# A change to a kernel

A Trainium2 kernel in raw Bass. Each change is traced through the code before it is run; then its result is given, and at the end why.

## The inputs

From the reference program:

~~~python
D_MODEL = 1024
BATCH = 1
SEQ = 512
DEPTH = 1
DEC_BATCH = 8
DEC_SEQ = 8
PAST_LEN = 4096
PAGE_SIZE = 128
POOL_WIDTH = D_MODEL // 2
POOL_WINDOWS = (2, 4, 8, 16)
N_POOL_GROUPS = len(POOL_WINDOWS)
POOL_GROUP = POOL_WIDTH // N_POOL_GROUPS
POOL_HIST = max(POOL_WINDOWS) - 1
N_HEADS = 8
HEAD_DIM = 64
ATTN_WIDTH = N_HEADS * HEAD_DIM
MOBA_BLOCK = 256
MOBA_TOPK = 3
Q_BLOCK = 128
ATTN_SCALE = HEAD_DIM ** -0.5
MIX_IN = POOL_WIDTH + 3 * ATTN_WIDTH
MIX_WIDTH = POOL_WIDTH + ATTN_WIDTH
N_GROUPS = 4
EXPERTS_PER_GROUP = 8
N_EXPERTS = N_GROUPS * EXPERTS_PER_GROUP
EXPERT_TOPK = 2
D_FF_EXPERT = D_MODEL // 2
ROW_BLOCK = 128
EPS = 1e-6
kernel_name = 'hymba_pool_moba_hmoe_step'
_drawn_inputs = setup_inputs
def setup_inputs(seed: int = 0) -> dict:
    key = jax.random.key(seed)
    ks = jax.random.split(key, 32)
    f32 = jnp.float32
    D = D_MODEL
    n_pages = PAST_LEN // PAGE_SIZE
    n_used = DEC_BATCH * n_pages
    n_phys = n_used + max(1, n_used // 4)
    def nrm(k, shape, scale):
        return jax.random.normal(k, shape, f32) * scale
    return {
        'x_prompt': nrm(ks[0], (BATCH, SEQ, D), 1.0),
        'x_sample': nrm(ks[1], (DEC_BATCH, DEC_SEQ, D), 1.0),
        'cache_k': nrm(ks[2], (DEPTH, n_phys, PAGE_SIZE, N_HEADS, HEAD_DIM), 1.0),
        'cache_v': nrm(ks[3], (DEPTH, n_phys, PAGE_SIZE, N_HEADS, HEAD_DIM), 1.0),
        'state_pool': nrm(ks[4], (DEPTH, DEC_BATCH, POOL_HIST, POOL_WIDTH), 1.0),
        'page_table': jax.random.permutation(ks[5], n_phys)[:n_used].reshape(DEC_BATCH, n_pages).astype(jnp.int32),
        'c_prompt': nrm(ks[6], (BATCH, D), 1.0),
        'c_sample': nrm(ks[7], (DEC_BATCH, D), 1.0),
        'w_ada': nrm(ks[8], (DEPTH, D, 6 * D), 0.5 * D ** -0.5),
        'b_ada': nrm(ks[9], (DEPTH, 6 * D), 0.01),
        'g_attn_norm': 1.0 + nrm(ks[10], (DEPTH, D), 0.02),
        'w_in': nrm(ks[11], (DEPTH, D, MIX_IN), D ** -0.5),
        'g_q': 1.0 + nrm(ks[12], (DEPTH, HEAD_DIM), 0.02),
        'g_k': 1.0 + nrm(ks[13], (DEPTH, HEAD_DIM), 0.02),
        'w_pool': nrm(ks[14], (DEPTH, N_POOL_GROUPS, POOL_GROUP, POOL_GROUP), POOL_GROUP ** -0.5),
        'pool_scale': 1.0 + nrm(ks[15], (DEPTH, POOL_WIDTH), 0.02),
        'w_out': nrm(ks[16], (DEPTH, MIX_WIDTH, D), MIX_WIDTH ** -0.5),
        'g_ffn_norm': 1.0 + nrm(ks[17], (DEPTH, D), 0.02),
        'w_group': nrm(ks[18], (DEPTH, D, N_GROUPS), D ** -0.5),
        'b_group': nrm(ks[19], (DEPTH, N_GROUPS), 0.01),
        'w_expert': nrm(ks[20], (DEPTH, D, N_EXPERTS), D ** -0.5),
        'b_expert': nrm(ks[21], (DEPTH, N_EXPERTS), 0.01),
        'w_gate': nrm(ks[22], (DEPTH, N_EXPERTS, D, D_FF_EXPERT), D ** -0.5),
        'w_up': nrm(ks[23], (DEPTH, N_EXPERTS, D, D_FF_EXPERT), D ** -0.5),
        'w_down': nrm(ks[24], (DEPTH, N_EXPERTS, D_FF_EXPERT, D), D_FF_EXPERT ** -0.5),
    }
def setup_inputs(seed=0):
    import zlib
    import numpy as np
    out = dict(_drawn_inputs(seed))
    spreads = {}
    factors = {'cache_v': 3.164,
     'b_ada': 3.716,
     'g_attn_norm': 2.992,
     'g_q': 8.0,
     'g_k': 2.809,
     'pool_scale': 8.0,
     'g_ffn_norm': 5.665,
     'b_group': 8.0,
     'b_expert': 31.433}
    for name, (base, spread) in spreads.items():
        noise = np.random.default_rng([zlib.crc32(name.encode()), seed]).standard_normal(out[name].shape)
        drawn = base * np.exp(spread * noise) if base else spread * noise
        out[name] = jnp.asarray(drawn.astype(out[name].dtype))
    for name, factor in factors.items():
        out[name] = (out[name] * factor).astype(out[name].dtype)
    return out
~~~

## The kernel

This version passes the check below. Parts that the changes do not touch are left out, as marked.

~~~python
import concourse.bass as bass
from concourse import mybir
from contextlib import ExitStack
import numpy as np
D = 1024
NP, NB, NQ = 512, 8, 8
NS = NB * NQ
NT = NP + NS
KT = D // 128
NSEQ = 1 + NB
PW, AW, HD, NH = 512, 512, 64, 8
HIST = 15
PAST, PAGE, BLK, TOPK = 4096, 128, 256, 3
NBLK = PAST // BLK
CH = 512
NCH = PAST // CH
PPC = CH // PAGE
NE, FF = 32, 512
RB = 64
MAXBLK = NE + 2 * NT // RB
NOV = MAXBLK - NE
TT = (NT + 127) // 128
EPS = 1e-6
OFF = -1e30
U = 4096
US = HIST + NQ
UW = HIST + NP + NB * US
def const_layout():
# ... lines 29 to 35 stand in the diff
    return out, at
def build_kernel(nc, d, o):
    f32, i32, u32 = mybir.dt.float32, mybir.dt.int32, mybir.dt.uint32
    ALU, ACT, AX = mybir.AluOpType, mybir.ActivationFunctionType, mybir.AxisListType
    ds = bass.ds
    ctx = ExitStack()
    with ctx:
        def sb(name, shape, dt=f32):
            return ctx.enter_context(nc.sbuf_tensor(name, shape, dt))
        def sem(name):
            return ctx.enter_context(nc.semaphore(name))
        ring = sb("ring", [128, 6 * U])
        wbuf = sb("wbuf", [128, U])
        xP = wbuf[:, :].rearrange("p (k t) -> p k t", k=KT)
        uxr = sb("uxr", [128, 4 * UW])
# ... lines 51 to 53 left out
        hP, hS = sb("hP", [128, KT, NP]), sb("hS", [128, KT, NS])
        mP, mS = hP, hS
        qP, kP = sb("qP", [128, 4, NP]), sb("kP", [128, 4, NP])
        vP = sb("vP", [128, NP // 128, AW])
# ... lines 58 to 60 left out
        big = sb("big", [128, PAST + 128 + 33 * 64])
        L = big[:, 0:PAST + 128]
# ... lines 63 to 67 left out
        C = {n: cst[:, a:a + w] for n, (a, w) in CL.items()}
        ones = sb("ones", [128, 128])
        cT = big[:, 6150:6150 + KT * NSEQ]
        tblS = sb("tblS", [128, 2, MAXBLK + 3], u32)
# ... lines 72 to 81 left out
        top8, topf = sb("top8", [128, 8]), sb("topf", [128, 8])
# ... lines 83 to 90 left out
        zr, halves = uxr[:, 2176:2176 + NT], uxr[:, 2176 + NT:2212 + NT]
        late_parts = [part[:, 256:512], mS[:, 0:4, :].rearrange("p k t -> p (k t)")]
        wpool = hP[:, 4, :].rearrange("p (g n) -> p g n", g=4)
        hist = big[:, 5640:5640 + 4 * NB * HIST].rearrange("p (g b t) -> p g b t", g=4, b=NB)
        tails = vP[:, :, :].rearrange("p a b -> p (a b)")[:, 2 * UW:2 * UW + 4 * NSEQ * HIST]
# ... lines 96 to 102 stand in the diff
        sumS, rS = kP[:, 1, 0:NS], kP[:, 1, NS:2 * NS]
        rms2 = sb("rms2", [128, 4])
        zst = [big[:, i * 512:(i + 1) * 512] for i in range(2)]
        B = [ctx.enter_context(nc.psum_tensor(f"bank{i}", [128, 512], f32)) for i in range(8)]
# ... lines 107 to 115 stand in the diff
            "wo_full0", "wo_full1", "mixP", "mixS", "mixS_copied", "mixS_turned", "res1", "res1S", "squared2",
# ... lines 117 to 128 stand in the diff
        y_scat = [sem(f"y_scattered{i}") for i in range(2)]
        e_full = [[sem(f"e_full{p}{i}") for i in range(3)] for p in range(2)]
        slot = [ring[:, i * U:(i + 1) * U].rearrange("p (k n) -> p k n", k=KT) for i in range(6)]
        kslot = [ring[:, i * 2048:(i + 1) * 2048].rearrange("p (g j s) -> p g j s", g=PPC, j=4) for i in range(8)]
        vslot = [ring[:, i * 2048:(i + 1) * 2048].rearrange("p (g n) -> p g n", g=PPC) for i in range(8)]
        wo = [ring[:, (4 + i) * U:(5 + i) * U].rearrange("p (k n) -> p k n", k=4) for i in range(2)]
        eslot = [[ring[:, (3 * p + i) * U:(3 * p + i + 1) * U] for i in range(3)] for p in range(2)]
        def chain(eng, sm, start=0):
            n = [0]
            def then(ins):
                n[0] += 1
                ins.then_inc(sm, 1)
                eng.wait_ge(sm, start + n[0])
# ... lines 142 to 151 left out
        at = [0]
# ... lines 153 to 170 left out
        wts = sb("wts", [128, 2, TT])
# ... lines 172 to 177 left out
        pos, ost, bno, far, blk_ = (cut(TT * 2) for _ in range(5))
        ovt = ri[:, 0:NOV * 32]
        ovn = hP[:, 0:2, :].rearrange("p k t -> p (k t)")[:, 0:NOV * 32]
        prod = ri[:, 576:576 + TT * 2 * 32]
        past = ri[:, 1400:1400 + TT * 2 * 8]
        ti = ri[:, 1024:1024 + 300].bitcast(u32)
        gidx = ti[:, 0:TT * 8].rearrange("p (t n) -> p t n", t=TT)
# ... lines 185 to 192 stand in the diff
        def mo(n):
# ... lines 194 to 196 left out
            return big[:, a:a + n]
        Xg = [mo(512) for _ in range(2)]
        XT = [mo(512) for _ in range(2)]
        gs = [mo(256) for _ in range(2)]
        aa = [mo(256) for _ in range(2)]
        aT = [mo(256) for _ in range(2)]
# ... lines 203 to 208 stand in the diff
            return nc.values_load_multi_w_load_instructions(
                ap, engines=(mybir.EngineType.SP,), min_val=0, max_val=d["v"].shape[0] - 1,
                skip_runtime_bounds_check_because="a page table names pages of the pool")[1]
# ... lines 212 to 218 stand in the diff
                   (2, "q", 3): 5, (2, "v", 0): 6, (2, "v", 5): 7}
        block = ctx.enter_context(nc.Block())
        @block.sync
        def _(sp):
            sp.sem_inc(s["kv_used"], 8)
            sp.dma_start(cT.rearrange("p (k s) -> p k s", s=NSEQ), d["cT"].rearrange("(k p) s -> p k s", p=128)).then_inc(s["small"], 16)
            sp.dma_start(gcols[:, :], d["gcols"]).then_inc(s["small"], 16)
            sp.dma_start(pages[:, :], d["pages"]).then_inc(s["small"], 16)
            sp.dma_start(cst[:, :], d["consts"]).then_inc(s["small"], 16)
            sp.dma_start(wbuf[:, :], d["xP"]).then_inc(s["x_in"], 16)
# ... lines 229 to 241 stand in the diff
                    return
# ... lines 243 to 246 left out
                    sp.wait_ge(s["zP"], 4)
# ... lines 248 to 254 stand in the diff
                for c in range(NCH):
                    at_ = chunk_pages(c)
                    late_ada(16 * b + c)
                    if b == 0 and c in (0, 2):
                        sp.wait_ge(s["ada_part"], 1 + c // 2)
# ... lines 260 to 284 left out
            def load_expert(e, p, blk=None):
                for i, w in enumerate((wg, wu, wd)):
                    if blk is not None:
                        sp.wait_ge(s[("gate_done", "gate_up", "down")[i]], blk + 1)
                    sp.dma_start(eslot[p][i], w[ds(e, 1), :, :].rearrange("a q n -> (a q) n")).then_inc(e_full[p][i], 16)
            for i, w in enumerate((wg, wu, wd)):
                sp.wait_ge(s["kv_used"], 8 + 2 * NCH * NB - NCH + 2 * i + 2)
                sp.dma_start(eslot[0][i], w[0]).then_inc(e_full[0][i], 16)
            sp.wait_ge(s["kv_used"], 8 + 2 * NCH * NB)
            sp.dma_start(eslot[1][0], wg[1]).then_inc(e_full[1][0], 16)
            sp.wait_ge(s["mixP"], 2 * KT)
# ... lines 296 to 301 stand in the diff
            sp.wait_ge(s["count_ready"], 1)
            n_pair = sp.value_load(nint[0:1, 0:1], min_val=NE // 2, max_val=MAXBLK // 2)
            with sp.Fori(0, n_pair - (NE // 2 - 1)) as i:
# ... lines 305 to 315 stand in the diff
                    a = 2 * (k * NT + 128 * t)
                    sp.dma_start(yb[t][k][0:r, :], y2[a:a + 2 * r, :].rearrange("(p h) n -> p (h n)", h=2))\
                        .then_inc(y_back[t], 16)
            yT = o["yT"].rearrange("(k p) t -> p k t", p=128)
            for t in range(TT - 1):
                sp.wait_ge(s["final"], KT * (t + 1))
# ... lines 322 to 327 stand in the diff
            pool.memset(ones[:, :], 1.0).then_inc(s["zeroed"], 1)
            pool.wait_ge(s["zeroed"], 1)
            pool.memset(scT[:, :], 0.0).then_inc(s["zeroed"], 1)
            pool.wait_ge(s["zeroed"], 2)
            pool.memset(vS[64:128, :], 0.0).then_inc(s["zeroed"], 1)
            pool.wait_ge(s["zeroed"], 3)
# ... lines 334 to 343 stand in the diff
            pool.wait_ge(s["zS_out"], 4)
            tv = tails.rearrange("p (g b t) -> p g b t", g=4, b=NSEQ)
            for g in range(4):
                pool.tensor_copy(tv[:, g, 1:NSEQ, :], uxs[:, g, :, NQ:US]).then_inc(s["tails_staged"], 1)
            pool.tensor_copy(tv[:, :, 0, :], uX[:, :, NP:NP + HIST]).then_inc(s["tails_staged"], 1)
            pool.wait_ge(s["tails_staged"], 5)
            for g in range(4):
                src = uX[:, g, :]
                for a in range(g + 1):
# ... lines 353 to 355 left out
                    if a == 0 and g:
# ... lines 357 to 367 stand in the diff
                                        bounds_check=2 * NT - 1, oob_is_err=False).then_inc(gathered[p], 16)
            def stage(dst, column, at):
                pool.sem_inc(s["settle"], 1)
                pool.tensor_copy(dst, column).then_inc(s["list_staged"], 1)
                pool.wait_ge(s["list_staged"], at)
            pool.memset(Xg[0], 0.0).then_inc(s["list_cleared"], 1)
            pool.memset(Xg[1], 0.0).then_inc(s["list_cleared"], 1)
            pool.wait_ge(s["listed_rows"], 1)
            pool.wait_ge(s["list_cleared"], 2)
            for n in range(3):
                if n == 2:
                    pool.wait_ge(s["x_turned"], 1)
                stage(gix[n % 2][:, :], tblS[:, 0, n:n + 1], n + 1)
# ... lines 381 to 402 stand in the diff
                act.activation(sq[:, k, NP:NT], xS[:, k, :], ACT.Square).then_inc(sq_s, 1)
            act.wait_ge(sum_s, 2)
            act.activation(rstd[:, 0:NP], B[4][:, :], ACT.Sqrt, scale=1.0 / D, bias=C["eps"])
            act.activation(rstd[:, NP:NT], B[5][:, 0:NS], ACT.Sqrt, scale=1.0 / D, bias=C["eps"]).then_inc(root_s, 1)
# ... lines 407 to 433 left out
        hsq = [vP[:, 0, 0:256], vP[:, 1, 0:256]] + [vP[:, m, :] for m in range(4)]
# ... lines 435 to 449 left out
        after = dict(zip(points[:-1], points[1:]))
# ... lines 451 to 461 left out
        def _(act):
# ... lines 463 to 467 left out
            for u in range(4):
                act.wait_ge(s["ada_part"], u + 1)
                act.activation((part[:, :], part2)[u % 2], B[u % 2][:, :], ACT.Copy).then_inc(s["ada_copied"], 1)
            norm_shift(act, s["h_scaled"], s["h_ready"], 0)
            def head_square(i):
                x = pieces[i][0]
                act.activation(hsq[i][:, 0:x.shape[1]], x, ACT.Square).then_inc(s["hsq"], 1)
            def head_root(i):
                w = pieces[i][0].shape[1]
                act.wait_ge(s["hsum"], i + 1)
# ... lines 478 to 484 stand in the diff
            head_root(1)
            act.wait_ge(s["normed"], 2)
            act.dma_start(o["kT"].rearrange("(j p) t -> p j t", p=128)[:, :, NP:NT], kS[:, :, :]).then_inc(s["stored"], 16)
            act.dma_start(o["v"][NP:NT, :], vS[0:NS, :]).then_inc(s["stored"], 16)
            def act_batch(b, extra):
                act.wait_ge(s["o_sum"], b + 1)
                for c in range(NCH):
# ... lines 492 to 494 left out
                    for n in range(2):
                        ins = act.activation(unused[2 * (c % 4) + n], B[c % 2][:, BLK * n:BLK * (n + 1)], ACT.Copy,
# ... lines 497 to 529 left out
                act.sem_inc(s["settle"], 1)
# ... lines 531 to 649 left out
            n_pair = act.value_load(nint[0:1, 0:1], min_val=NE // 2, max_val=MAXBLK // 2)
# ... lines 651 to 668 left out
        def _(dve):
# ... lines 670 to 701 left out
                dve.scalar_tensor_tensor(x, x, (gq, gk)[which], r, ALU.mult, ALU.mult).then_inc(s["normed"], 1)
# ... lines 703 to 710 left out
            def dve_batch(b, extra):
# ... lines 712 to 714 left out
                for h in range(2):
                    ins = dve.tensor_scalar(qst[64 * h:64 * h + 64, :, NQ * h:NQ * h + NQ],
# ... lines 717 to 725 left out
                for c in range(NCH):
# ... lines 727 to 731 left out
                    ins = dve.tensor_reduce(bmax[:, 2 * c:2 * c + 2], L[:, CH * c:CH * (c + 1)].rearrange("p (n k) -> p n k", n=2),
# ... lines 733 to 737 left out
                dve.sem_inc(s["settle"], 1)
                then2(dve.max(top8[:, :], gsum[:, :]))
                dve.sem_inc(s["settle"], 1)
# ... lines 741 to 767 left out
                then(dve.tensor_tensor(start, src[:, HIST:HIST + 16], C["share"][:, 16 * g:16 * g + 16], ALU.mult))
# ... lines 769 to 832 left out
                    dve.tensor_tensor(spread.rearrange("p (t n) -> p t n", t=4), C["ident"].unsqueeze(1).to_broadcast([128, 4, 128]),
                                      rms2[:, :].unsqueeze(2).to_broadcast([128, 4, 128]), ALU.mult).then_inc(s["rms_spread"], 1)
# ... lines 835 to 844 left out
            then(dve.tensor_tensor(halves, C["ident"][:, 0:36], C["ident"][:, 64:100], ALU.add))
# ... lines 846 to 875 left out
            for t in range(TT):
                ins = dve.max(gtop[:, t, :], lg8[:, t, :])
            then(ins)
            for t in range(TT):
                ins = dve.max_index(gidx[:, t, :], gtop[:, t, :], lg8[:, t, :])
# ... lines 881 to 884 left out
            then(dve.tensor_tensor(goh, C["iota"][:, 0:4].unsqueeze(1).to_broadcast([128, TT, 4]),
                                   gif.unsqueeze(2).to_broadcast([128, TT, 4]), ALU.is_equal))
# ... lines 887 to 890 left out
            for t in range(TT):
                ins = dve.max(etop[:, t, :], ein[:, t, :])
            then(ins)
            for t in range(TT):
                ins = dve.max_index(eidx[:, t, :], etop[:, t, :], ein[:, t, :])
# ... lines 896 to 901 left out
            then(dve.tensor_tensor(hotv, C["iota"][:, 0:NE].unsqueeze(1).to_broadcast([128, 2 * TT, 32]),
                                   ek.unsqueeze(2).to_broadcast([128, 2 * TT, 32]), ALU.is_equal))
            h4 = hot.rearrange("p (t k e) -> p t k e", t=TT, k=2)
            then(dve.tensor_tensor(hotm, h4[:, :, 0, :], h4[:, :, 1, :], ALU.add))
            then(dve.tensor_tensor(hotm, hotm, C["valid"].unsqueeze(2).to_broadcast([128, TT, 32]), ALU.mult))
# ... lines 907 to 929 left out
            then(dve.scalar_tensor_tensor(pos, bno, -float(RB), pos, ALU.mult, ALU.add))
# ... lines 931 to 933 left out
            then(dve.tensor_tensor(ost, ost, far, ALU.mult))
# ... lines 935 to 949 stand in the diff
            then(dve.tensor_reduce(oveif[0:1, :], nv, AX.X, ALU.add))
            then(dve.tensor_scalar(oveif[0:1, :], oveif[0:1, :], float(NE - 1), None, ALU.min))
# ... lines 952 to 984 stand in the diff
                dve.wait_ge(s["weighted"], t + 1)
                dve.scalar_tensor_tensor(yc[t % 2][0:r, :], yb[t][1][0:r, :], wts[0:r, 1, t:t + 1], yc[t % 2][0:r, :],
                                         ALU.mult, ALU.add).then_inc(s["combined"], 1)
            combine(0)
            for t in range(TT):
                if t < TT - 1:
                    combine(t + 1)
                for f in range(2):
                    dve.wait_ge(s["c_turned"], 2 * t + f + 1)
                    bank = B[2 * (t % 2) + f]
# ... lines 995 to 1009 left out
        def _(pe):
# ... lines 1011 to 1019 left out
            pe.sem_inc(s["y_out"], 2)
# ... lines 1021 to 1023 left out
            def ada_part(bank, w):
# ... lines 1025 to 1027 left out
                last.then_inc(s["ada_part"], 1)
            def columns(u):
                pe.wait_ge(s["ada_copied"], u + 1)
                pe.wait_ge(s["ada_done"], u + 1)
                for c in range(4):
                    last = pe.matmul(B[2 + u % 2][:, NSEQ * c:NSEQ * (c + 1)], (part[:, :], part2)[u % 2][:, 128 * c:128 * c + 128],
# ... lines 1034 to 1040 stand in the diff
            columns(3)
# ... lines 1042 to 1048 stand in the diff
                                         start=k == 0, stop=k == KT - 1)
                last.then_inc(s["zS"], 1)
# ... lines 1051 to 1068 left out
            def pe_batch(b, extra):
# ... lines 1070 to 1118 left out
                pe.transpose(B[2][:, 256:384], On, C["ident"]).then_inc(s["oT"], 1)
            pe.wait_ge(s["h_ready"], KT)
            for b in range(4):
                def tiles(kind, c):
                    if (b, kind, c) in cols_at:
                        j = cols_at[b, kind, c]
                        pe.wait_ge(s["ada_copied"], 4 + 2 * j + 2)
                        for i in range(4):
                            last = pe.matmul(B[7][:, NSEQ * i:NSEQ * (i + 1)], late_parts[i // 2][:, 128 * (i % 2):128 * (i % 2) + 128],
                                             C["sel"], start=True, stop=True)
# ... lines 1129 to 1135 stand in the diff
                        ada_part(B[7], slot[late_slot[j]])
                    if (b, kind, c) in sum_at:
# ... lines 1138 to 1141 left out
                    if b == 3 and kind == "v" and 2 <= c < 6:
                        g = c - 2
                        if g == 0:
                            pe.wait_ge(s["pooled"], 4)
# ... lines 1146 to 1279 left out
            def tok(k, t):
# ... lines 1281 to 1290 left out
            pe.wait_ge(s["hot"], 1)
# ... lines 1292 to 1351 stand in the diff
    c = np.zeros((128, width), np.float32)
    def put(name, a):
        at, w = lay[name]
        c[:a.shape[0], at:at + w] = a.reshape(a.shape[0], -1)
# ... lines 1356 to 1371 left out
    nbias = np.where(ok, slope[:, :, None] * (si[None, None] - q[:, :, None]), OFF)
    put("newbias", np.where(live[:, None, None], nbias, 0.0))
    put("iota", np.tile(np.arange(64), (128, 1)))
    t = np.arange(16)
# ... lines 1376 to 1387 stand in the diff
def kernel(**inputs):
# ... lines 1389 to 1408 left out
        "w_ada": units(a["w_ada"][0]), "w_in": units(a["w_in"][0]), "w_out": tiles(a["w_out"][0].reshape(2, 512, D)), "w_pool": a["w_pool"][0],
# ... lines 1410 to 1428 left out
~~~

## The check

Each version is built for the chip and then run in the instruction-level simulator with its race detector on. The run must end, and the outputs must be finite and agree with the reference within bounds. A version can fail by a data race, a semaphore race, a deadlock, NaN or inf, wrong values, a read of memory that it has not written, or a refusal by the build. The simulator fills memory that was never written with NaN and refuses most reads of bytes that still belong to an earlier tile. The race detector takes semaphore waits and drains, with what follows from them, as order. Queue order serves between TensorE's matmuls and transposes, except in the row-tile case below; on another engine it does not order a compute instruction's write after an earlier compute instruction's read, whatever the distance. It also counts as data races, when nothing orders them, two engines on one PSUM bank and 32-partition quadrant, reads included; two matmuls from different row tiles of one tiling mode into one bank and quadrant; and two Pool instructions in which different Q7 cores both read or both write the same 16 partitions, the cores being counted from each operand's start partition. A wait on an engine's compute instruction covers its earlier compute instructions. Most reads of SBUF or PSUM bytes last written under another tensor's name are refused, padding included.

## Change 1, to the kernel above

~~~diff
--- before.py
+++ after.py
@@ -29,7 +29,7 @@
     at, out = 0, {}
     for name, width in (("ident", 128), ("sel", NSEQ), ("heads", 128), ("before", 128), ("causal", NP),
                         ("jbias", BLK), ("blockoff", NBLK), ("newbias", NB * NS), ("iota", 64),
-                        ("share", 4 * 16), ("valid", TT), ("payload", TT * 4), ("thr", 9),
+                        ("share", 4 * 16), ("valid", TT), ("payload", TT * 2), ("thr", 9),
                         ("slopes", NH), ("eps", 1), ("two", NOV // 2), ("ovid", NOV), ("half", 1), ("dump", 1)):
         out[name] = (at, width)
         at += width
@@ -96,7 +96,7 @@
         win1, win2 = (vP[:, :, :].rearrange("p a b -> p (a b)")[:, i * UW:(i + 1) * UW] for i in range(2))
         part2 = big[:, 5 * 1024:5 * 1024 + 512]
         zoS = big[:, 9 * 512:10 * 512]
-        addS = [big[:, (20 + i) * 256:(21 + i) * 256] for i in range(2)]
+        addS = [big[:, (8 + i) * 256:(9 + i) * 256] for i in range(2)]
         sqt = [qP[:, i, :] for i in range(2)]
         sqa, spread = qP[:, 2, :], qP[:, 3, :]
         sqS = kP[:, 0, :].rearrange("p (k t) -> p k t", k=KT)
@@ -107,9 +107,9 @@
         h2d = nc.dram_tensor("h2d", (2 * NT, 512), f32, kind="Internal").ap()
         y2 = nc.dram_tensor("y2", (4 * NT, 512), f32, kind="Internal").ap()
         s = {n: sem(n) for n in (
-            "small", "x_in", "late_in", "wpool_in", "zeroed", "silu", "ada_part", "ada_copied", "ada_cols",
+            "small", "x_in", "filled", "wpool_in", "zeroed", "silu", "ada_part", "ada_copied", "ada_cols",
             "ada_done", "squared", "sums", "rooted", "h_scaled", "h_ready", "zP", "zS", "zS_copied", "zS_turned", "zP_out", "zS_out",
-            "hist_placed", "tails_staged", "hsq", "hsum", "hroot", "normed", "pooled", "ypool", "ypool_out",
+            "placed", "tails_staged", "hsq", "hsum", "hroot", "normed", "pooled", "ypool", "ypool_out",
             "q_staged", "new_scored", "new_out", "kv_used", "s_out", "g_summed", "exp_bias", "probs", "turned", "turned_out",
             "newT", "newT_out", "o_sum", "rinv_ready", "o_scaled", "oT", "oT_out", "w2_full", "x_back",
             "p_scores", "p_logits", "p_neg", "p_exp", "p_prob", "p_turned", "p_turned_out", "p_out", "p_valued", "p_stored",
@@ -117,12 +117,10 @@
             "sq_summed", "sums2", "rooted2", "rms_spread", "rms_out", "sqS_done", "sumS_ready", "sumS_out", "rootS", "h2S_ready",
             "routeS", "routeS_copied", "route_scoresS", "h_scaled2", "h2_ready", "h2_turn",
             "h2_out", "h2_stored", "route_parts", "route_copied", "route_scores", "g_exp_in", "g_exp", "hot", "ranked", "listed", "lists_summed",
-            "listed_rows", "list_staged", "list_cleared", "x_turned", "xT_ready", "gate_done", "gate_up", "count_ready", "silu_ready", "act_ready", "a_turned",
+            "listed_rows", "weights_listed", "weights_summed", "last_spread", "list_staged", "list_cleared", "x_turned", "xT_ready", "gate_done", "gate_up", "count_ready", "silu_ready", "act_ready", "a_turned",
             "aT_ready", "down", "y_out", "weighted", "combined", "c_turned", "final", "stored",
             "dve", "choice", "sum_ready", "pool", "settle")}
-        w_full = [sem(f"w_full{i}") for i in range(4)]
-        win_full = [sem(f"win_full{i}") for i in range(4)]
-        ada_full = {i: sem(f"ada_full{i}") for i in (4, 5)}
+        slot_full = [sem(f"slot_full{i}") for i in range(6)]
         kv_full = [sem(f"kv_full{i}") for i in range(8)]
         gathered = [sem(f"gathered{i}") for i in range(2)]
         y_back = [sem(f"y_back{i}") for i in range(TT)]
@@ -185,8 +183,8 @@
         eidx = ti[:, 40:40 + TT * 8].rearrange("p (t n) -> p t n", t=TT)
         oveif = cut(NOV)
         npf = cut(2)
-        nint = sb("nint", [1, 3 + NOV], i32)
-        rows = vP[:, :, :].rearrange("p a b -> p (a b)")[:, 0:2 * TT * 128].rearrange("p (x h r) -> p x h r", h=2, r=RB)
+        nint = sb("nint", [1, 4 + NOV], i32)
+        rows = vP[:, :, :].rearrange("p a b -> p (a b)")[:, 0:2 * TT * RB].rearrange("p (x r) -> p x r", r=RB)
         blks = ri[:, 0:2 * TT * 3 * MAXBLK].rearrange("p (x c b) -> p x c b", c=3, b=MAXBLK)
         first = rms2[0:1, :]
         o_ = [0]
@@ -203,6 +201,11 @@
         Yo = [mo(512) for _ in range(2)]
         gix = [topi[:, i:i + 1] for i in range(2)]
         six = [topi[:, 2 + i:3 + i] for i in range(2)]
+        spread_last = big[:, 5120:5120 + NT]
+        count2 = big[:, 5120 + NT:5120 + 2 * NT]
+        wtab = big[:, 5120 + 2 * NT:5120 + 2 * NT + MAXBLK]
+        last_two = topf[:, 0:2]
+        zeros = uxr[:, 0:512]
         yb = [[ring[:, (2 * i + j) * 1024:(2 * i + j + 1) * 1024] for j in range(2)] for i in range(TT)]
         yc = [ring[:, (2 * TT + i) * 1024:(2 * TT + 1 + i) * 1024] for i in range(2)]
         def sp_pages(ap):
@@ -212,7 +215,7 @@
         uxs = uX[:, :, HIST + NP:UW].rearrange("p g (b t) -> p g b t", b=NB)
         late_load = (2, 12, 16, 22, 27, 33, 38, 43)
         late_slot = (5, 5, 4, 5, 4, 5, 4, 5)
-        late_nth = (1, 2, 1, 3, 2, 4, 3, 5)
+        late_nth = (2, 3, 2, 4, 3, 5, 4, 6)
         late_at = {(0, "q", 3): 0, (0, "v", 5): 1, (1, "q", 2): 2, (1, "q", 7): 3, (1, "v", 4): 4,
                    (2, "q", 2): 5, (2, "q", 7): 6, (2, "v", 4): 7}
         cols_at = {(0, "q", 4): 0, (0, "v", 6): 1, (1, "q", 3): 2, (1, "v", 0): 3, (1, "v", 5): 4,
@@ -229,13 +232,13 @@
             sp.dma_start(uxr[:, NT:NT + KT * NS], d["xS"]).then_inc(s["x_in"], 16)
             w_ada, w_in = d["w_ada"], d["w_in"]
             for u in range(4):
-                sp.dma_start(ring[:, u * U:(u + 1) * U], w_ada[u]).then_inc(w_full[u], 16)
+                sp.dma_start(ring[:, u * U:(u + 1) * U], w_ada[u]).then_inc(slot_full[u], 16)
             for u in range(2):
-                sp.dma_start(ring[:, (4 + u) * U:(5 + u) * U], w_in[u]).then_inc(win_full[u], 16)
-            sp.dma_start(big[:, 5640:5640 + 4 * NB * HIST], d["hist"]).then_inc(s["late_in"], 16)
+                sp.dma_start(ring[:, (4 + u) * U:(5 + u) * U], w_in[u]).then_inc(slot_full[4 + u], 16)
+            sp.dma_start(big[:, 5640:5640 + 4 * NB * HIST], d["hist"]).then_inc(s["filled"], 16)
             for u in (2, 3):
                 sp.wait_ge(s["ada_part"], u + 1)
-                sp.dma_start(ring[:, u * U:(u + 1) * U], w_in[u]).then_inc(win_full[u], 16)
+                sp.dma_start(ring[:, u * U:(u + 1) * U], w_in[u]).then_inc(slot_full[u], 16)
             sp.wait_ge(s["small"], 64)
             def late_ada(x):
                 if x not in late_load:
@@ -248,7 +251,7 @@
                 else:
                     sp.wait_ge(s["ada_part"], 4 + (1 if j == 1 else j - 1))
                 i = late_slot[j]
-                sp.dma_start(ring[:, i * U:(i + 1) * U], w_ada[4 + j]).then_inc(ada_full[i], 16)
+                sp.dma_start(ring[:, i * U:(i + 1) * U], w_ada[4 + j]).then_inc(slot_full[i], 16)
             def batch_loads(b):
                 def chunk_pages(c):
                     return sp_pages(pages[0:1, ds(PPC * NCH * b + PPC * c, PPC)])
@@ -296,6 +299,9 @@
             sp.wait_ge(s["mixS"], 1)
             sp.dma_start(eslot[1][1], wu[1]).then_inc(e_full[1][1], 16)
             sp.dma_start(eslot[1][2], wd[1]).then_inc(e_full[1][2], 16)
+            sp.wait_ge(s["zeroed"], 5)
+            sp.dma_start(y2.rearrange("(p j) n -> p j n", p=128), zeros.unsqueeze(1).to_broadcast([128, 4 * NT // 128, 512]))\
+                .then_inc(s["filled"], 16)
             with sp.Fori(1, NE // 2 - 1) as i:
                 for p in range(2):
                     load_expert(2 * i + p, p, 2 * i + p - 2)
@@ -305,11 +311,9 @@
                 for p in range(2):
                     e = sp.value_load(nint[0:1, ds(1 + 2 * i + p, 1)], min_val=0, max_val=NE - 1)
                     load_expert(e, p, 2 * i + (NE + p - 4))
-            for p in range(2):
-                sp.wait_ge(y_scat[p], 16 * n_pair + 16)
-            for p in range(2):
-                sp.sem_inc(s["settle"], 1)
-                sp.wait_ge(gathered[p], 16 * n_pair + 16 * (2 - p))
+            sp.wait_ge(y_scat[0], 16 * n_pair + 16)
+            sp.wait_ge(y_scat[1], 16 * n_pair)
+            sp.sem_inc(s["settle"], 1)
             for t in range(TT):
                 r = min(128, NT - 128 * t)
                 for k in range(2):
@@ -322,6 +326,10 @@
                 sp.dma_start(yT[:, :, 128 * t:128 * t + 128], xP[:, :, 128 * t:128 * t + 128]).then_inc(s["stored"], 16)
             sp.wait_ge(s["final"], KT * (TT - 1) + 2)
             sp.dma_start(yT[:, :, NP:NT], xS[:, :, :]).then_inc(s["stored"], 16)
+            for p in range(2):
+                sp.sem_inc(s["settle"], 1)
+                sp.wait_ge(gathered[p], 16 * n_pair + 16 * (2 - p))
+            sp.sem_inc(s["settle"], 1)
             sp.wait_ge(s["stored"], (5 + TT) * 16)
         @block.gpsimd
         def _(pool):
@@ -334,10 +342,10 @@
             pool.wait_ge(s["h_scaled"], 1 + KT)
             pool.memset(uX[:, :, 0:HIST], 0.0).then_inc(s["zeroed"], 1)
             pool.wait_ge(s["zeroed"], 4)
-            pool.wait_ge(s["late_in"], 16)
+            pool.wait_ge(s["filled"], 16)
             for g in range(4):
-                pool.tensor_copy(uxs[:, g, :, 0:HIST], hist[:, g, :, :]).then_inc(s["hist_placed"], 1)
-            pool.wait_ge(s["hist_placed"], 4)
+                pool.tensor_copy(uxs[:, g, :, 0:HIST], hist[:, g, :, :]).then_inc(s["placed"], 1)
+            pool.wait_ge(s["placed"], 4)
             then, n = chain(pool, s["pool"])
             pool.wait_ge(s["normed"], 2)
             pool.wait_ge(s["zP_out"], 4)
@@ -357,11 +365,20 @@
                         pool.wait_ge(s["pooled"], g)
                     then(pool.tensor_tensor(dst[:, lo:UW], src[:, lo:UW], src[:, lo - k:UW - k], ALU.add))
                     src = dst
+            pool.wait_ge(s["ypool_out"], 4)
+            pool.memset(zeros, 0.0).then_inc(s["zeroed"], 1)
+            pool.wait_ge(s["zeroed"], 5)
             for k in range(KT):
                 pool.wait_ge(s["h_scaled2"], k + 1)
                 pool.tensor_scalar(hP[:, k, :], hP[:, k, :], modT[:, 3 * KT + k, 0:1], None, ALU.add).then_inc(s["h2_ready"], 1)
+            pool.wait_ge(s["mixS"], 1)
+            pool.tensor_scalar(spread_last[:, 0:64], C["iota"], 2.0, C["half"], ALU.mult, ALU.add).then_inc(s["placed"], 1)
+            pool.wait_ge(s["placed"], 5)
+            for j in range(NT // 64):
+                pool.tensor_scalar(count2[:, 64 * j:64 * j + 64], spread_last[:, 0:64], 128.0 * j + 2, None, ALU.add)\
+                    .then_inc(s["placed"], 1)
             pool.wait_ge(s["count_ready"], 1)
-            n_pair = pool.value_load(nint[0:1, 0:1], min_val=NE // 2, max_val=MAXBLK // 2)
+            n_last = pool.value_load(nint[0:1, 3 + NOV:4 + NOV], min_val=NE // 2 - 1, max_val=MAXBLK // 2 - 1)
             pool.wait_ge(s["h2_stored"], 16 * TT)
             def gather(p):
                 pool.indirect_dma_start(Xg[p], None, h2d, bass.IndirectOffsetOnAxis(gix[p][:, :], 0),
@@ -381,22 +398,31 @@
                 gather(n % 2)
             for p in range(2):
                 pool.dma_start(first[:, 2 * p:2 * p + 2], d["consts"][p:p + 1, 0:2]).then_inc(y_scat[p], 16)
-            with pool.Fori(0, n_pair) as i:
+            def pool_expert(i, p, last):
+                q = 1 - p
+                pool.wait_ge(gathered[q], 16 * i + 16 * (p + 1))
+                stage(gix[q][:, :], tblS[:, 0, ds(2 * i + (p + 3), 1)], 4 * i + (2 * p + 4))
+                pool.wait_ge(s["x_turned"], 2 * i + p + 2)
+                pool.sem_inc(s["settle"], 1)
+                gather(q)
+                if last:
+                    return
+                pool.wait_ge(y_scat[p], 16 * i + 16)
+                stage(six[p][:, :], tblS[:, 1, ds(2 * i + p, 1)], 4 * i + (2 * p + 5))
+                pool.wait_ge(s["y_out"], 2 * i + p + 3)
+                pool.wait_ge(y_scat[1 - p], 16 * i + 16 * (p + 1))
+                pool.sem_inc(s["settle"], 1)
+                pool.indirect_dma_start(y2, bass.IndirectOffsetOnAxis(six[p][:, :], 0), Yo[p], None,
+                                        bounds_check=4 * NT - 1, oob_is_err=False)\
+                    .then_inc(y_scat[p], 16)
+            pool.wait_ge(s["filled"], 32)
+            with pool.Fori(0, n_last) as i:
                 for p in range(2):
-                    q = 1 - p
-                    pool.wait_ge(gathered[q], 16 * i + 16 * (p + 1))
-                    stage(gix[q][:, :], tblS[:, 0, ds(2 * i + (p + 3), 1)], 4 * i + (2 * p + 4))
-                    pool.wait_ge(s["x_turned"], 2 * i + p + 2)
-                    pool.sem_inc(s["settle"], 1)
-                    gather(q)
-                    pool.wait_ge(y_scat[p], 16 * i + 16)
-                    stage(six[p][:, :], tblS[:, 1, ds(2 * i + p, 1)], 4 * i + (2 * p + 5))
-                    pool.wait_ge(s["y_out"], 2 * i + p + 3)
-                    pool.wait_ge(y_scat[1 - p], 16 * i + 16 * (p + 1))
-                    pool.sem_inc(s["settle"], 1)
-                    pool.indirect_dma_start(y2, bass.IndirectOffsetOnAxis(six[p][:, :], 0), Yo[p], None,
-                                            bounds_check=4 * NT - 1, oob_is_err=False)\
-                        .then_inc(y_scat[p], 16)
+                    pool_expert(i, p, False)
+            pool.tensor_copy(last_two[:, 0:1], tblS[:, 0, ds(2 * n_last + 1, 1)]).then_inc(s["last_spread"], 1)
+            pool.tensor_copy(last_two[:, 1:2], wtab[:, ds(2 * n_last + 1, 1)]).then_inc(s["last_spread"], 1)
+            pool_expert(n_last, 0, False)
+            pool_expert(n_last, 1, True)
         def norm_roots(act, sq_s, sum_s, root_s):
             for k in range(KT):
                 act.activation(sq[:, k, 0:NP], xP[:, k, :], ACT.Square)
@@ -478,7 +504,7 @@
                 act.activation(hrt[i][:, 0:w], hbank[i][:, 0:w], ACT.Sqrt, scale=1.0 / HD, bias=C["eps"])\
                     .then_inc(s["hroot"], 1)
             act.wait_ge(s["zS_out"], 4)
-            act.wait_ge(s["hist_placed"], 4)
+            act.wait_ge(s["placed"], 4)
             head_square(0)
             head_square(1)
             head_root(0)
@@ -935,15 +961,12 @@
             then(dve.tensor_tensor(blk_, ost, ek, ALU.add))
             blk2 = blk_.rearrange("p (t k) -> p t k", k=2)
             then(dve.scalar_tensor_tensor(blk2, blk2, 1.0, C["valid"].unsqueeze(2).to_broadcast([128, TT, 2]), ALU.add, ALU.mult))
-            then(dve.tensor_tensor(rows, C["iota"].unsqueeze(1).unsqueeze(1).to_broadcast([128, 2 * TT, 2, RB]),
-                                   pos.unsqueeze(2).unsqueeze(2).to_broadcast([128, 2 * TT, 2, RB]), ALU.is_equal))
+            then(dve.tensor_tensor(rows, C["iota"].unsqueeze(1).to_broadcast([128, 2 * TT, RB]),
+                                   pos.unsqueeze(2).to_broadcast([128, 2 * TT, RB]), ALU.is_equal))
             then(dve.tensor_tensor(blks[:, :, 0, :], C["iota"][:, 1:MAXBLK + 1].unsqueeze(1).to_broadcast([128, 2 * TT, MAXBLK]),
                                    blk_.unsqueeze(2).to_broadcast([128, 2 * TT, MAXBLK]), ALU.is_equal))
-            pay = C["payload"].rearrange("p (x c) -> p x c", c=2)
-            for c in range(2):
-                ins = dve.tensor_tensor(blks[:, :, 1 + c, :], blks[:, :, 0, :],
-                                        pay[:, :, c:c + 1].to_broadcast([128, 2 * TT, MAXBLK]), ALU.mult)
-                ins.then_inc(s["listed"], 1)
+            dve.tensor_tensor(blks[:, :, 1, :], blks[:, :, 0, :],
+                              C["payload"].unsqueeze(2).to_broadcast([128, 2 * TT, MAXBLK]), ALU.mult).then_inc(s["listed"], 1)
             nv = ovn[0:1, 0:NOV * 32].rearrange("p (o e) -> p o e", e=32)
             then(dve.tensor_tensor(nv, C["ovid"][0:1, :].unsqueeze(2).to_broadcast([1, NOV, 32]),
                                    incl[0:1, :].unsqueeze(1).to_broadcast([1, NOV, 32]), ALU.is_ge))
@@ -952,33 +975,47 @@
             then(dve.tensor_scalar(ovn[0:1, 0:NOV // 2], C["two"][0:1, 0:NOV // 2], incl[0:1, 31:32], None, ALU.is_lt))
             then(dve.tensor_reduce(npf[0:1, 1:2], ovn[0:1, 0:NOV // 2], AX.X, ALU.add))
             then(dve.tensor_scalar(nint[0:1, 0:1], npf[0:1, 1:2], float(NE // 2), None, ALU.add))
+            then(dve.tensor_scalar(nint[0:1, 3 + NOV:4 + NOV], npf[0:1, 1:2], float(NE // 2 - 1), None, ALU.add))
             then(dve.tensor_copy(nint[0:1, 1:3], C["iota"][0:1, NE - 2:NE]))
             then(dve.tensor_copy(nint[0:1, 3:3 + NOV], oveif[0:1, :]))
             dve.sem_inc(s["count_ready"], 1)
+            dve.wait_ge(s["lists_summed"], 1)
+            named = B[5][:, 0:MAXBLK]
+            free, scat, back = (hP[:, 2, MAXBLK * i:MAXBLK * (i + 1)] for i in range(3))
+            dve.tensor_scalar(back, named, 2.0 * NT + 1, -2.0 * NT, ALU.is_gt, ALU.mult)
+            then(dve.tensor_scalar(free, named, 1.0, C["dump"], ALU.is_lt, ALU.mult))
+            then(dve.scalar_tensor_tensor(scat, named, C["half"], free, ALU.add, ALU.add))
+            then(dve.tensor_tensor(tblS[:, 0, 0:MAXBLK], scat, back, ALU.add))
+            then(dve.tensor_copy(tblS[:, 1, 0:MAXBLK], scat))
+            dve.sem_inc(s["listed_rows"], 1)
             dve.wait_ge(s["g_exp"], 1)
             then(dve.tensor_reduce(gw, gexp, AX.X, ALU.add))
             dve.wait_ge(s["g_exp"], 2)
             then(dve.scalar_tensor_tensor(eden, eex, 1.0, gw, ALU.add, ALU.mult))
             then(dve.reciprocal(wts[:, 0, :], eden))
             then(dve.tensor_tensor(wts[:, 1, :], wts[:, 0, :], eex, ALU.mult))
-            n_pair = dve.value_load(nint[0:1, 0:1], min_val=NE // 2, max_val=MAXBLK // 2)
-            dve.wait_ge(s["lists_summed"], 1)
-            ls = B[5][:, 0:3 * MAXBLK].rearrange("p (c b) -> p c b", c=3)
-            free = ovt[:, 0:MAXBLK]
-            free2 = ovt[:, MAXBLK:2 * MAXBLK]
-            then(dve.tensor_scalar(free, ls[:, 0, :], -1.0, 1.0, ALU.mult, ALU.add))
-            then(dve.scalar_tensor_tensor(free2, free, C["dump"], ls[:, 1, :], ALU.mult, ALU.add))
-            then(dve.scalar_tensor_tensor(free, free, C["dump"], ls[:, 2, :], ALU.mult, ALU.add))
-            then(dve.tensor_scalar(tblS[:, 0, 0:MAXBLK], free2, C["half"], None, ALU.add))
-            then(dve.tensor_scalar(tblS[:, 1, 0:MAXBLK], free, C["half"], None, ALU.add))
-            dve.sem_inc(s["listed_rows"], 1)
-            with dve.Fori(0, n_pair) as i:
+            dve.tensor_tensor(blks[:, :, 2, :].rearrange("p (t k) b -> p t k b", k=2),
+                              blks[:, :, 0, :].rearrange("p (t k) b -> p t k b", k=2),
+                              wts[:, :, :].rearrange("p k t -> p t k").unsqueeze(3).to_broadcast([128, TT, 2, MAXBLK]),
+                              ALU.mult).then_inc(s["weights_listed"], 1)
+            dve.wait_ge(s["weights_summed"], 1)
+            then(dve.tensor_copy(wtab, B[3][:, 0:MAXBLK]))
+            n_last = dve.value_load(nint[0:1, 3 + NOV:4 + NOV], min_val=NE // 2 - 1, max_val=MAXBLK // 2 - 1)
+            def dve_expert(i, p):
+                dve.wait_ge(s["silu_ready"], 2 * i + p + 1)
+                dve.tensor_tensor(aa[p], gs[p], B[2][:, 0:256], ALU.mult).then_inc(s["act_ready"], 1)
+                dve.wait_ge(s["down"], 2 * i + p + 1)
+                dve.wait_ge(y_scat[p], 16 * i + 16)
+                dve.tensor_copy(Yo[p], B[4 + p][:, :]).then_inc(s["y_out"], 1)
+            with dve.Fori(0, n_last) as i:
                 for p in range(2):
-                    dve.wait_ge(s["silu_ready"], 2 * i + p + 1)
-                    dve.tensor_tensor(aa[p], gs[p], B[2][:, 0:256], ALU.mult).then_inc(s["act_ready"], 1)
-                    dve.wait_ge(s["down"], 2 * i + p + 1)
-                    dve.wait_ge(y_scat[p], 16 * i + 16)
-                    dve.tensor_copy(Yo[p], B[4 + p][:, :]).then_inc(s["y_out"], 1)
+                    dve_expert(i, p)
+            dve.wait_ge(s["last_spread"], 2)
+            dve.wait_ge(s["placed"], 14)
+            dve.tensor_scalar(spread_last, count2, last_two[:, 0:1], last_two[:, 1:2], ALU.is_equal, ALU.mult)\
+                .then_inc(s["last_spread"], 1)
+            for p in range(2):
+                dve_expert(n_last, p)
             def combine(t):
                 r = min(128, NT - 128 * t)
                 dve.wait_ge(y_back[t], 32)
@@ -1034,7 +1071,7 @@
                                      C["sel"], start=True, stop=True)
                 last.then_inc(s["ada_cols"], 1)
             for u in range(4):
-                pe.wait_ge(w_full[u], 16)
+                pe.wait_ge(slot_full[u], 16)
                 ada_part(B[u % 2], slot[u])
                 if u:
                     columns(u - 1)
@@ -1042,7 +1079,7 @@
             pe.wait_ge(s["h_scaled"], 1)
             for n, units in enumerate(((0, 1), (3, 2))):
                 for i in units:
-                    pe.wait_ge(win_full[i], 16)
+                    pe.wait_ge(slot_full[(4, 5, 2, 3)[i]], 16 if i < 2 else 32)
                 for k in range(KT):
                     for h, i in enumerate(units):
                         last = pe.matmul(B[5 + n][64 * h:64 * h + 64, :], hS[:, k, :], slot[(4, 5, 2, 3)[i]][:, k, :],
@@ -1129,7 +1166,7 @@
                         last.then_inc(s["ada_cols"], 1)
                     if (b, kind, c) in late_at:
                         j = late_at[b, kind, c]
-                        pe.wait_ge(ada_full[late_slot[j]], 16 * (late_nth[j]))
+                        pe.wait_ge(slot_full[late_slot[j]], 16 * late_nth[j])
                         pe.wait_ge(s["ada_done"], 6 + j)
                         if j == 6:
                             pe.wait_ge(s["hroot"], 6)
@@ -1292,60 +1329,75 @@
             pe.matmul(B[7][:, 0:32 * TT], ones[:, :], cnt[:, 0:TT, :].rearrange("p t e -> p (t e)"), start=True, stop=False)
             pe.matmul(B[7][:, 0:32 * TT], C["before"], hotm.rearrange("p t e -> p (t e)"), start=False, stop=True)
             pe.matmul(B[7][:, 32 * TT:32 * TT + 32], ones[:, :], cnt[:, TT, :], start=True, stop=True).then_inc(s["ranked"], 1)
-            pe.wait_ge(s["listed"], 2)
-            for x in range(2 * TT):
-                last = pe.matmul(B[5][:, 0:3 * MAXBLK], rows[:, x, :, :].rearrange("p h r -> p (h r)"),
-                                 blks[:, x, :, :].rearrange("p c b -> p (c b)"), start=x == 0, stop=x == 2 * TT - 1)
-            last.then_inc(s["lists_summed"], 1)
+            def list_sum(bank, c):
+                for x in range(2 * TT):
+                    for h in range(2):
+                        last = pe.matmul(bank[64 * h:64 * h + 64, 0:MAXBLK], rows[:, x, :], blks[:, x, c, :],
+                                         start=x == 0, stop=x == 2 * TT - 1)
+                return last
+            pe.wait_ge(s["listed"], 1)
+            list_sum(B[5], 1).then_inc(s["lists_summed"], 1)
             pe.wait_ge(s["count_ready"], 1)
-            n_pair = pe.value_load(nint[0:1, 0:1], min_val=NE // 2, max_val=MAXBLK // 2)
+            n_last = pe.value_load(nint[0:1, 3 + NOV:4 + NOV], min_val=NE // 2 - 1, max_val=MAXBLK // 2 - 1)
+            pe.wait_ge(s["weights_listed"], 1)
+            list_sum(B[3], 2).then_inc(s["weights_summed"], 1)
             def turn_rows(p):
                 for c in range(4):
                     last = pe.transpose(B[0][:, 128 * c:128 * c + 128], Xg[p][:, 128 * c:128 * c + 128], C["ident"])
                 last.then_inc(s["x_turned"], 1)
             pe.wait_ge(gathered[0], 16)
             turn_rows(0)
-            with pe.Fori(0, n_pair) as i:
+            def pe_expert(i, p):
+                xv = XT[p].rearrange("q (c h r) -> q c h r", c=4, h=2)
+                pe.wait_ge(s["xT_ready"], 2 * i + p + 1)
+                for w in range(2):
+                    pe.wait_ge(e_full[p][w], 16 * i + 16)
+                    wv = eslot[p][w].rearrange("q (k n) -> q k n", k=KT)
+                    for k in range(KT):
+                        h, c = divmod(k, 4)
+                        for f in range(2):
+                            last = pe.matmul(B[1 + w][64 * f:64 * f + 64, 0:256], xv[:, c, h, :],
+                                             wv[:, k, 256 * f:256 * f + 256], start=k == 0, stop=k == KT - 1)
+                    if w == 0:
+                        last.then_inc(s["gate_done"], 1)
+                last.then_inc(s["gate_up"], 1)
+                pe.wait_ge(gathered[1 - p], 16 * i + 16 * (p + 1))
+                turn_rows(1 - p)
+                pe.wait_ge(s["act_ready"], 2 * i + p + 1)
+                for c in range(2):
+                    last = pe.transpose(B[3][:, 128 * c:128 * c + 128], aa[p][:, 128 * c:128 * c + 128], C["ident"])
+                last.then_inc(s["a_turned"], 1)
+                pe.wait_ge(s["aT_ready"], 2 * i + p + 1)
+                pe.wait_ge(e_full[p][2], 16 * i + 16)
+                pe.wait_ge(s["y_out"], 2 * i + p + 1)
+                av = aT[p].rearrange("q (c f r) -> q c f r", c=2, f=2)
+                wv = eslot[p][2].rearrange("q (k n) -> q k n", k=FF // 128)
+                for k in range(FF // 128):
+                    f, c = divmod(k, 2)
+                    for h in range(2):
+                        last = pe.matmul(B[4 + p][64 * h:64 * h + 64, :], av[:, c, f, :], wv[:, k, 512 * h:512 * h + 512],
+                                         start=k == 0, stop=k == FF // 128 - 1)
+                last.then_inc(s["down"], 1)
+            with pe.Fori(0, n_last) as i:
                 for p in range(2):
-                    xv = XT[p].rearrange("q (c h r) -> q c h r", c=4, h=2)
-                    pe.wait_ge(s["xT_ready"], 2 * i + p + 1)
-                    for w in range(2):
-                        pe.wait_ge(e_full[p][w], 16 * i + 16)
-                        wv = eslot[p][w].rearrange("q (k n) -> q k n", k=KT)
-                        for k in range(KT):
-                            h, c = divmod(k, 4)
-                            for f in range(2):
-                                last = pe.matmul(B[1 + w][64 * f:64 * f + 64, 0:256], xv[:, c, h, :],
-                                                 wv[:, k, 256 * f:256 * f + 256], start=k == 0, stop=k == KT - 1)
-                        if w == 0:
-                            last.then_inc(s["gate_done"], 1)
-                    last.then_inc(s["gate_up"], 1)
-                    pe.wait_ge(gathered[1 - p], 16 * i + 16 * (p + 1))
-                    turn_rows(1 - p)
-                    pe.wait_ge(s["act_ready"], 2 * i + p + 1)
-                    for c in range(2):
-                        last = pe.transpose(B[3][:, 128 * c:128 * c + 128], aa[p][:, 128 * c:128 * c + 128], C["ident"])
-                    last.then_inc(s["a_turned"], 1)
-                    pe.wait_ge(s["aT_ready"], 2 * i + p + 1)
-                    pe.wait_ge(e_full[p][2], 16 * i + 16)
-                    pe.wait_ge(s["y_out"], 2 * i + p + 1)
-                    av = aT[p].rearrange("q (c f r) -> q c f r", c=2, f=2)
-                    wv = eslot[p][2].rearrange("q (k n) -> q k n", k=FF // 128)
-                    for k in range(FF // 128):
-                        f, c = divmod(k, 2)
-                        for h in range(2):
-                            last = pe.matmul(B[4 + p][64 * h:64 * h + 64, :], av[:, c, f, :], wv[:, k, 512 * h:512 * h + 512],
-                                             start=k == 0, stop=k == FF // 128 - 1)
-                    last.then_inc(s["down"], 1)
+                    pe_expert(i, p)
+            for p in range(2):
+                pe_expert(n_last, p)
             for t in range(TT):
                 r = min(128, NT - 128 * t)
                 pe.wait_ge(s["combined"], t + 1)
                 if t >= 2:
                     pe.wait_ge(s["final"], KT * (t - 1))
+                if t == 0:
+                    pe.wait_ge(s["last_spread"], 3)
+                    pe.wait_ge(s["y_out"], 2 * n_last + 4)
                 for k in range(KT):
-                    last = pe.transpose(B[2 * (t % 2) + k // 4][:, 128 * (k % 4):128 * (k % 4) + r],
-                                        yc[t % 2][0:r, 128 * k:128 * k + 128], C["ident"][0:r, 0:r])
-                    if k % 4 == 3:
+                    h, c = divmod(k, 4)
+                    to = B[2 * (t % 2) + h][:, 128 * c:128 * c + r]
+                    pe.matmul(to, yc[t % 2][0:r, 128 * k:128 * k + 128], C["ident"][0:r, 0:r], start=True, stop=False)
+                    last = pe.matmul(to, Yo[1][64 * h:64 * h + 64, 128 * c:128 * c + 128],
+                                     spread_last[64 * h:64 * h + 64, 128 * t:128 * t + r], start=False, stop=True)
+                    if c == 3:
                         last.then_inc(s["c_turned"], 1)
 def constants():
     lay, width = const_layout()
@@ -1376,12 +1428,12 @@
     put("share", np.tile(np.concatenate([1.0 / np.minimum(t + 1, 2 << g) for g in range(4)]), (128, 1)))
     tok = 128 * np.arange(TT)[None] + p[:, None]
     put("valid", (tok < NT) * 1.0)
-    put("payload", np.stack([np.stack([2 * tok, 2 * (k * NT + tok)], -1) for k in range(2)], 2))
+    put("payload", np.stack([2 * (k * NT + tok) + 2 for k in range(2)], 2))
     put("thr", np.tile(RB * (np.arange(9) + 1), (128, 1)))
     put("slopes", np.tile(2.0 ** -(np.arange(NH) + 1.0), (128, 1)))
     put("eps", np.full((128, 1), EPS))
     put("two", np.tile(2 * np.arange(NOV // 2), (128, 1)))
-    put("half", p[:, None] // RB)
+    put("half", p[:, None] // RB - 2)
     put("dump", np.full((128, 1), 8 * NT))
     put("ovid", np.tile(np.arange(NOV), (128, 1)))
     return c
~~~

### Trace

1. The hunks, in order.
- `payload` narrows from `TT * 4` to `TT * 2`; `addS` moves from `big` 5120..5632 to 2048..2560.
- `late_in`, `hist_placed` become `filled`, `placed`; new semaphores `weights_listed`, `weights_summed`, `last_spread`; `w_full`, `win_full`, `ada_full` merge into `slot_full[6]`, and `late_nth` rises by one.
- `nint` gains one word; `rows` halves to 64 columns per x.
- New names in `big`: `spread_last` 5120..5696, `count2` 5696..6272, `wtab` 6272..6322; also `last_two` in `topf`, `zeros` in `uxr` 0..512.
- SP fills `y2` with zeros, waits for fewer scatters, and waits for `gathered` at the end.
- Pool makes `zeros` and `count2`, and peels the last pair; block `2 * n_last + 1` is not scattered.
- DVE builds `tblS` from one list, builds `wtab` from `B[3]`, peels the last pair, and writes `spread_last`.
- PE uses `list_sum` into `B[5]` and `B[3]`, peels the last pair, and replaces each final transpose by two matmuls.
- Constants `payload` and `half` change.

2. Sizes. MAXBLK = 32 + 1152/64 = 50 and TT = 5. `big` has 4096 + 128 + 2112 = 6336 columns, and `wtab` ends at 6322. `payload` stacks two [128, 5] arrays into 10 columns, equal to `TT * 2`. `nint` has indices 0 to 3 + NOV. The zero fill has 4·576 = 2304 rows = 128·18, and `4 * NT // 128` is 18. All fit.

3. `slot_full`. Slots 0 and 1 receive 16 once. Slots 2 and 3 receive 16 from `w_ada` and then 16 from `w_in`, issued after `ada_part` 3 and 4, which follow PE's waits for 16. PE then waits for 32. Slots 4 and 5 receive 16 first. Late loads in slot 5 are j = 0, 1, 3, 5, 7 with nth 2, 3, 4, 5, 6; slot 4 has j = 2, 4, 6 with 2, 3, 4. The counts match. The printed `else` branch waits for an `ada_part` value; the other branches are partly left out, though `sp.wait_ge(s["zP"], 4)` is visible.

4. `filled` and `placed`. `filled` is 16 from `hist`, then 32 from the zero fill. The second DMA follows `zeroed` 5, which Pool raises after its wait for 16, so increments cannot mix. `placed` is 4, then 5, then 5 + 9 = 14 (NT // 64 = 9); DVE waits for 14. ACT's wait for 4 precedes `mixS`, and Pool's fifth increment follows `mixS`. Closed.

5. Can `zeros` damage live data? It covers part of `uX`, group 0. Pool waits for `ypool_out` 4 first. The lines that could place another live tensor in `uxr` 0..512 are left out. The printed `d["xS"]` load begins at 576 and `zr` at 2176, neither inside it.

6. List arithmetic. A named entry holds 2(k·576 + tok) + 2; a free one is 0. `half` is h - 2. So `scat` = 2(k·576 + tok) + h, a `y2` row. `back` subtracts 1152 when the value exceeds 1153: k = 0 reaches at most 1152 and k = 1 starts at 1154, so the gather row is 2·tok + h. A free entry gives 4606 or 4607, outside both bounds. Each DVE instruction has at most one PSUM input. `back` carries no increment, but the wait on the next instruction covers it.

7. Could invalid tokens bring NaN through `blks[:, :, 2, :]`? `reciprocal(wts[:, 0, :], eden)` already covers all 128 partitions in the passing version, and the check rejects NaN on the way, so those weights are finite and multiplied by zero. Closed.

8. `list_sum` writes partitions 0..63 and 64..127 of a bank, both with K = 128. The Trainium skill's PSUM page limits a `first_mm` clear to the bank's written quadrants, so the two interleaved groups keep separate bits. `B[3]` is written after `weights_listed`, which follows `g_exp` 2. DVE's read of `B[3]` precedes its first `act_ready`, and PE's first `a` transpose into `B[3]` waits for that. Earlier readers of `B[3]` stand in omitted lines.

9. Loop counts. Take n_pair = 16, n_last = 15. `y_scat[0]` gets 16 + 16·16 = 272, and SP waits for 16·16 + 16 = 272. `y_scat[1]` gets 16 + 15·16 = 256, and SP waits for 256. DVE at i = 15, p = 1 waits for `y_scat[1]` at 256, reached. `y_out` starts at 2 and ends at 34; PE waits for 2·15 + 4 = 34. `gathered[0]` gets 16·18 = 288, waited as 16·16 + 32 = 288; `gathered[1]` gets 272, waited as 272. A middle trip i = 7, p = 1 stages at 4·7 + 6 = 34 and then 4·7 + 7 = 35, consecutive. No hang.

10. Does SP load `yb` over weights that the last block still reads? `yb` spans 0..10240 of `ring` and `yc` 10240..12288. `eslot[0]` is 0..12288 and `eslot[1]` starts at 12288. The last block uses p = 1. The last p = 0 block is finished once `y_scat[0]` is full. Closed.

11. `wtab` read by Pool: in its loop Pool waits for `y_out` of at least 3, which needs a DVE copy issued after `then(dve.tensor_copy(wtab, ...))`. `last_two[:, 0:1]` becomes 2·tok + h as a float; `count2` is 2i + h - 2 + 128j + 2 = 2t + h. They match, and free rows never do. `spread_last` is rewritten after `placed` 14 and `last_spread` 2, and PE waits for `last_spread` 3. The missing scatter leaves zero rows in `y2`, and the spread matmul adds weight times `Yo[1]`. The values are right if the matmuls execute in order.

12. The final matmuls, t = 0: r = 128. The first has K = 128 from partition 0; the second has K = 64 from partition 64h. Bank is `B[h]`, so the K = 64 tile at row 0 writes `B[0]` and the one at row 64 writes `B[1]`. Are two row tiles of one mode in one bank here? No: the first matmul is in full-height mode. t = 1 to 3 have the same shapes.

13. t = 4: r = min(128, 576 - 512) = 64. The first matmul is `pe.matmul(to, yc[t % 2][0:r, 128 * k:128 * k + 128], C["ident"][0:r, 0:r], start=True, stop=False)`, with K = 64 on partitions 0..63, row tile 0 of the 64-row mode. For k = 4, h = 1, c = 0, `to` is `B[1][:, 0:64]`. The next is `pe.matmul(to, Yo[1][64 * h:64 * h + 64, ...], spread_last[64 * h:64 * h + 64, ...], start=False, stop=True)`, on partitions 64..127, row tile 64 of the same mode. Both have M = 128 and write all four quadrants of `B[1]`. Does anything separate them? They are adjacent on PE with no wait. The Trainium skill's PSUM page says different row tiles may not access one bank at the same time, software must synchronise them, and a violation raises a collision or gives silently wrong sums. The check likewise excludes row tiles from queue order. The pair repeats for k = 5, 6, 7, and each following c alternates rows again. This stays open and is a fault.

14. For h = 0 at t = 4 both matmuls use rows 0..63, so queue order serves.

15. Weighing. Semaphore counts, index arithmetic, sizes and ring reuse close on the printed lines. The moves of `addS` and `zeros` rest partly on omitted lines. The fault of step 13 is present on every schedule: for the last token tile, row tiles 0 and 64 write and accumulate into the same bytes of `B[1]` with no wait between them. The forecast is a data race reported as a PSUM row-tile conflict.

Verdict before the run: it fails with a data race (chance of passing: 10 in 100).

### Result

The version failed with a data race.

~~~text
PsumBankConflict: PSUM bank conflict (core 0): PE WRITE(bank1) and the earlier PE WRITE(bank1) both use PSUM bank 1, partitions 0-31, and nothing orders them: the earlier instruction is PE instruction #3897 and engine PE is only synchronized with PE instructions through #3872. PSUM collision: two Tensor Engine matmuls from different row tiles (stationary operands at SBUF partitions 0 and 64, tiling mode 64x128) write the same PSUM bank quadrant (partitions 0-127 and 0-127) without ordering. The PE array runs different row tiles of one tiling mode concurrently; on trn2 this is NRT error 1004 (PSUM_COLLISION) at 4 or more fp32 columns per matmul and silently wrong sums at 1-2 columns.
Prior Instruction I-10216 :  PE Matmult out=[dt.float32@bank1_set:[[512, 128], [1, 64]]] in=[dt.float32@cst_set:[[1879, 64], [1, 64]], dt.float32@ring_set+10752:[[24576, 64], [1, 128]]] start_tensor_calc=True stop_tensor_calc=False tile_size=(64, 128) tile_position=(0, 0) 
Current Instruction I-10217 :  PE Matmult out=[dt.float32@bank1_set:[[512, 128], [1, 64]]] in=[dt.float32@big_set+411136:[[6336, 64], [1, 64]], dt.float32@big_set+409600:[[6336, 64], [1, 128]]] start_tensor_calc=False stop_tensor_calc=True tile_size=(64, 128) tile_position=(64, 0) 
~~~

## Trying a fix

Step 13 found it: at t = 4 the K = 64 matmul from `yc[0]` (`ring` 10752, tile position (0, 0)) and the one from `Yo[1]` (tile position (64, 0)) write bank1 unordered. The first must become full height; the second must keep its row half.

~~~diff
--- before.py
+++ after.py
@@ -1395,5 +1395,5 @@
                     h, c = divmod(k, 4)
                     to = B[2 * (t % 2) + h][:, 128 * c:128 * c + r]
-                    pe.matmul(to, yc[t % 2][0:r, 128 * k:128 * k + 128], C["ident"][0:r, 0:r], start=True, stop=False)
+                    pe.matmul(to, yc[t % 2][:, 128 * k:128 * k + 128], C["ident"][:, 0:r], start=True, stop=False)
                     last = pe.matmul(to, Yo[1][64 * h:64 * h + 64, 128 * c:128 * c + 128],
                                      spread_last[64 * h:64 * h + 64, 128 * t:128 * t + r], start=False, stop=True)
~~~

At t = 4 the first matmul now has K = 128, the pairing that t = 0 to 3 already use, and `B[1]` sees only row tile 64 besides. Rows 64 to 127 of `yc[0]` hold the finite values of t = 2, and `C["ident"]` is zero there in columns 0 to 63, so the sum is unchanged. The counts stay. The risk is a later fault in the stores or values, which the stopped run did not reach. Chance of passing: 88 in 100.

The patched version passed the check.

The pass confirms that the full-height first matmul removes the conflict at t = 4, and that the stores and values which the stopped run had not reached also hold; the patched version was not run on a chip. The patch cures the fault: it adds no wait and gives up no part of the change. It does rely on the finite rows left in `yc[0]` and the zeros of `C["ident"]`. Full height is one cure, not the only one: a wait on the earlier matmul's completion before each matmul from another row tile would also order them.

## Why change 1 failed

The rule stands in the check and on the Trainium skill's PSUM page: queue order does not separate different row tiles of one tiling mode on one bank and quadrant. Before the change, each final transpose read `yc[t % 2][0:r, ...]` from partition 0, so even the short tile used a single row tile.

A chip would be harmed: each matmul writes 64 fp32 columns, above the four at which the page gives error 1004 (not run here).

The trace in hindsight. The forecast was right, by the right cause. Step 13 decided it, and it holds. Recounted and in agreement: 288 and 272 for `gathered`, 272 and 256 for `y_scat`, 34 for `y_out`, 4606 and 4607 for free entries. Steps 3, 5 and 8 rested partly on left-out lines, and step 7 leaned on the earlier version's pass for finite weights. The patched version keeps all those lines, so its pass settles these doubts for the check.

To carry over. When a transpose is replaced by accumulating matmuls, recompute K and the start partition of each for the short last tile: a slice `0:r` with r = 64 beside one at partition 64 gives two row tiles of one mode in one bank, and where they write the same quadrant they need a completion wait or an explicit drain between them, or another shape.
